# A change to a kernel

A Trainium2 kernel in raw Bass. Each change is traced through the code before it is run; then its result is given, and at the end why.

## The inputs

From the reference program:

~~~python
D_MODEL = 2048
BATCH = 1
SEQ = 512
DEPTH = 1
ATT_HEADS = 8
ATT_QK_DIM = 64
ATT_V_DIM = 2 * ATT_QK_DIM
D_ATT = ATT_HEADS * ATT_V_DIM
D_ATT_QK = ATT_HEADS * 2 * ATT_QK_DIM
Q_BLOCK = 128
D_SSM = D_MODEL // 2
SSM_GROUP = 16
SSM_GROUPS = D_SSM // SSM_GROUP
SSM_STATE = 64
DT_MIN = 1e-3
DT_MAX = 1e-1
IN_SIZES = (D_ATT_QK, D_ATT_QK, D_ATT, D_ATT, D_SSM, D_SSM, D_MODEL, D_MODEL)
N_IN = sum(IN_SIZES)
RMS_EPS = 1e-6
DEPTH_2 = 2
HEAD_DIM = 128
N_HEADS_NA = 6
N_HEADS_DIL = 6
N_HEADS_MEM = 4
W_NA = N_HEADS_NA * HEAD_DIM
W_DIL = N_HEADS_DIL * HEAD_DIM
W_MEM = N_HEADS_MEM * HEAD_DIM
MIX_WIDTH = W_NA + W_DIL + W_MEM
IN_SPLITS = (W_NA,) * 4 + (W_DIL,) * 4 + (W_MEM,) * 2
IN_COLS = sum(IN_SPLITS)
N_MEM = 256
GRID_W = 64
NA_WIN_ROWS = 8
NA_WIN_COLS = 16
NA_QCOL_BLOCK = 16
NA_KCOL_BLOCK = 32
DIL_CONFIGS = ((128, 1), (512, 4), (2048, 16))
ROPE_THETA = 10000.0
EPS = 1e-6
NEG = -1e30
SCALE = HEAD_DIM ** -0.5
_drawn_inputs = setup_inputs
def setup_inputs(seed=0):
    out = dict(first_inputs(seed))
    for name, value in second_inputs(seed + 1).items():
        if name != "x":
            out[name + "_2"] = value
    return out
def setup_inputs(seed=0):
    import zlib
    import numpy as np
    out = dict(_drawn_inputs(seed))
    spreads = {}
    factors = {'ln_gain': 4.833,
     'q_norm_gain': 8.0,
     'k_norm_gain': 8.0,
     'lambda_q1': 8.0,
     'lambda_q2': 3.78,
     'lambda_k2': 5.806,
     'subln_gain': 8.0,
     'ssm_lambda_re': 64.0,
     'ssm_lambda_im': 63.36,
     'ssm_log_dt': 63.264,
     'ssm_b_re': 64.0,
     'ssm_b_im': 64.0,
     'ssm_c_re': 64.0,
     'ssm_c_im': 64.0,
     'ssm_d': 4.272,
     'b_glu': 8.0,
     'norm_g_2': 8.0,
     'na_rpb_2': 8.0,
     'mem_norm_g_2': 8.0,
     'final_g_2': 7.515}
    for name, (base, spread) in spreads.items():
        noise = np.random.default_rng([zlib.crc32(name.encode()), seed]).standard_normal(out[name].shape)
        drawn = base * np.exp(spread * noise) if base else spread * noise
        out[name] = __import__('jax').numpy.asarray(drawn.astype(out[name].dtype))
    for name, factor in factors.items():
        out[name] = (out[name] * factor).astype(out[name].dtype)
    return out
~~~

## The kernel

This version passes the check below. Parts that the changes do not touch are left out, as marked.

~~~python
import math
from contextlib import ExitStack
import concourse.bass as bass
from concourse import mybir
F32 = mybir.dt.float32
F32R = mybir.dt.float32r
ALU = mybir.AluOpType
ACT = mybir.ActivationFunctionType
AXX = mybir.AxisListType.X
P = 128
SEQ = 512
D = 2048
KT = D // P
N_MEM = 256
LAYERS = 2
H_DIFF, H_NA, H_DIL, H_MEM = 8, 6, 6, 4
H_LAYER = H_NA + H_DIL + H_MEM
QB = SEQ // P
SSM_TILES = 8
# ... lines 20 to 23 left out
GRID_W, WIN, KCOLS, QCOLS = 64, 16, 32, 16
ROWS = SEQ // GRID_W
BIAS_J = 48
# ... lines 27 to 30 left out
U_MEM = 0
U_DIFF = U_MEM + LAYERS * 2 * H_MEM
U_SSM = U_DIFF + 4 * H_DIFF
SSM_UNITS = 6
# ... lines 35 to 37 left out
U_OUT = U_PROJ + KT
U_LAYER = U_OUT + KT
LAYER_UNITS = 4 * H_NA + 4 * H_DIL + 2 * H_MEM + KT
# ... lines 41 to 44 left out
R_OUT = R_PROJ + 2 * KT
R_LAYER = R_OUT + KT
# ... lines 47 to 64 left out
def program(nc, w, xT, memT, small, consts, tab, namask, rpb, ssmp, bre, bim, cre, cim, out,
            xs, zs, sgs, ys, mkv):
    ctx = ExitStack()
    with ctx:
        def sb(name, shape, dt=F32):
            return ctx.enter_context(nc.sbuf_tensor(name, shape, dt))
        def sem(name):
            return ctx.enter_context(nc.semaphore(name))
        wraw = sb("wraw", [P, 2, D])
        whi = sb("whi", [P, 2, D], F32R)
        wlo = sb("wlo", [P, 2, D], F32R)
        acth = sb("acth", [P, KT, SEQ], F32R)
        actl = sb("actl", [P, KT, SEQ], F32R)
        big = sb("big", [P, KT, SEQ])
# ... lines 79 to 90 left out
        ident, ones, ones64, rot = (const_of(n) for n in ("ident", "ones", "ones64", "rot"))
# ... lines 92 to 126 left out
        hbuf = pl(4, SEQ)
        ssq = pl(SEQ)
        nrstd = pl(SEQ)
        sq4 = pl(4, SEQ)
# ... lines 131 to 148 left out
        padBC = pl(4, P)
# ... lines 150 to 162 left out
        bank = [ctx.enter_context(nc.psum_tensor(f"bank{i}", [P, SEQ], F32)) for i in range(8)]
        ACC = bank[0:2]
        OUTB = bank[7]
        S_DIFF = {(0, 0): 2, (0, 1): 3, (1, 0): 4, (1, 1): 5, (2, 0): 3, (2, 1): 5, (3, 0): 6, (3, 1): 2}
        T_DIFF = {0: 2, 1: 4, 2: 3, 3: 5}
# ... lines 168 to 170 left out
        acc_ready = sem("acc_ready")
        acc_free = sem("acc_free")
# ... lines 173 to 205 left out
        x_loaded = sem("x_loaded")
        x_saved = sem("x_saved")
        tab_loaded = sem("tab_loaded")
        n_sq = sem("n_sq")
# ... lines 210 to 215 left out
        n_lo = sem("n_lo")
# ... lines 217 to 231 left out
        c_pad = sem("c_pad")
        c_tr = sem("c_tr")
# ... lines 234 to 253 left out
        c_rotd = sem("c_rotd")
        c_xd = sem("c_xd")
        x_ssq = sem("x_ssq")
# ... lines 257 to 262 stand in the diff
            eng.wait_ge(phase, N_ENG * n)
        def diff_head(i, p):
            n = 2 * i + p
            return ("diff", n + 1, n + 1, p, U_DIFF // 2 + 2 * n, n + 8, 0)
        def na_head(l, i, p):
            n = 2 * i + p
            return ("na", H_DIFF + H_LAYER * l + n + 1, H_NA * l + n + 1, p,
                    U_LAYER // 2 + LAYER_UNITS // 2 * l + 2 * n, n, l)
        def dil_head(l, i, p):
            n = 2 * i + p
            return ("dil", H_DIFF + H_LAYER * l + H_NA + n + 1, H_DIL * l + n + 1, p,
                    U_LAYER // 2 + LAYER_UNITS // 2 * l + 2 * H_NA + 2 * n, H_NA + n, l)
        def mem_head(l, i, p):
# ... lines 276 to 296 stand in the diff
            if kind == "mem":
                at = [("q", m, 0), ("g", m, 1)]
# ... lines 299 to 304 stand in the diff
            return t.rearrange("p (c r) -> p r c", r=ROWS)
        def by_row(t):
            return t.rearrange("p (r c) -> p r c", r=ROWS)
        block = ctx.enter_context(nc.Block())
        @block.sync
        def _(sp):
            for s in range(2):
                sp.dma_start(wraw[:, s, :], w[s, :, :]).then_inc(w_loaded[s], 16)
            with sp.Fori(1, N_STREAM // 2) as m:
# ... lines 314 to 317 left out
        @block.tensor
        def _(pe):
            for signal, events in ((s_ready, 4), (t_ready, 4), (v_ready, 1), (o_ready, 1), (d_stat, 2),
# ... lines 321 to 341 stand in the diff
                def ready(a):
                    if a % 4 == 0:
                        pe.wait_ge(sp_lo, base + a // 4 + 1)
                return ready
            def scores(head, b):
                kind, g, hk, p = head[:4]
                if kind == "diff":
# ... lines 349 to 358 left out
                    for c in range(2):
                        half = slice(c * 64, c * 64 + 64)
                        last = pe.matmul(bank[S_DIFF[b, c]][:, 0:width], q_sb[half, p, b * P:(b + 1) * P],
                                         k_sb[half, p, 0:width], start=True, stop=True)
                    last.then_inc(s_ready, 1)
# ... lines 364 to 370 left out
                into = bank[2 + b]
                if kind == "na":
                    k0, n = keys_from(b), ROWS * KCOLS
                    last = pe.matmul(into[:, 0:n], q_sb[:, p, b * P:(b + 1) * P], k_sb[:, p, k0:k0 + n],
                                     start=True, stop=True)
                else:
                    n = SEQ if kind == "dil" else N_MEM
                    last = pe.matmul(into[:, 0:n], q_sb[:, p, b * P:(b + 1) * P], k_sb[:, p, 0:n], start=True, stop=True)
                last.then_inc(s_ready, 1)
            def blocks_of(kind, b):
                return {"diff": b + 1, "dil": QB, "na": 2, "mem": 2}[kind]
            def transposes(head, b):
                kind, g = head[:2]
                pe.wait_ge(p_done, 4 * (g - 1 + CR) + b + 1)
                into = bank[T_DIFF[b] if kind == "diff" else 2 + b]
                slot = (b % 2) * 2 if kind == "diff" else b
                for j in range(blocks_of(kind, b)):
                    last = pe.transpose(into[:, j * P:(j + 1) * P], prob[:, slot, j * P:(j + 1) * P], ident)
                last.then_inc(t_ready, 1)
            def values(head):
# ... lines 391 to 394 left out
                if kind == "na":
                    for b in range(QB):
                        for j in range(2):
                            last = pe.matmul(OUTB[:, b * P:(b + 1) * P], vkey[:, 2 * b + j, :],
                                             probT[:, j, b * P:(b + 1) * P], start=j == 0, stop=j == 1)
                else:
                    n = 2 if kind == "mem" else QB
                    for j in range(n):
                        q0 = j * P if kind == "diff" else 0
                        last = pe.matmul(OUTB[:, q0:], vkey[:, j, :], probT[:, j, q0:], start=j == 0, stop=j == n - 1)
                last.then_inc(o_ready, 1)
            def prepare_qk(head):
                kind, g, hk, p = head[:4]
                if kind == "diff":
                    for j, b in ((0, 4), (1, 2)):
                        pe.wait_ge(d_sq, 2 * (hk - 1 + CR) + j + 1)
                        pe.matmul(bank[b][:, :], ones64, sqbuf[:, j, :], start=True, stop=True).then_inc(d_stat, 1)
                if kind == "dil":
                    for j, (b, t) in enumerate(((4, q_sb), (2, k_sb))):
                        if j == 0:
                            pe.wait_ge(acc_free, units_of(head)[1][3] + 3)
                        pe.matmul(bank[b][:, :], rot, t[:, p, :], start=True, stop=True).then_inc(r_ready, 1)
            def values_by_key(head):
                kind, g, hk, p = head[:4]
                if kind == "mem":
                    pe.wait_ge(kv_loaded, 32 * hk)
                else:
                    pe.wait_ge(acc_free, units_of(head)[2][3] + 3)
                if kind == "na":
                    pe.wait_ge(y_done, g - 1 + CR)
                    for b in range(QB):
                        for j in range(2):
# ... lines 427 to 429 left out
                            last = pe.transpose(bank[6 if n < 4 else 7][:, (n % 4) * P:(n % 4 + 1) * P], keys, ident)
                else:
# ... lines 432 to 457 stand in the diff
                if proj:
                    prepare_qk(proj)
                if attn and attn[0] == "diff":
                    pe.wait_ge(o_sq, attn[2] + CR)
                    pe.matmul(bank[3][:, :], ones, sqbuf[:, 2, :], start=True, stop=True).then_inc(o_stat, 1)
                unit(3)
                if proj:
                    values_by_key(proj)
            def memory_stat():
                for j in range(4):
                    pe.wait_ge(n_sq, j + 1)
                    for a in range(4):
                        last = pe.matmul(bank[2][:, 0:N_MEM], ones, sq4[:, a, 0:N_MEM], start=j + a == 0,
                                         stop=j + a == 6)
                    last.then_inc(n_sq_read, 1)
                pe.wait_ge(n_sq_read, 4)
                pe.sem_inc(n_stat, 1)
            def x_stat():
                pe.wait_ge(x_ssq, 3)
                for a in range(4):
                    last = pe.matmul(bank[3][:, :], ones, hbuf[:, a, :], start=a == 0, stop=a == 3)
                last.then_inc(n_stat, 1)
            def norm_stat(n):
                pe.wait_ge(pool_ssq, KT * (n - 2) + 1)
                pe.matmul(bank[2][:, :], ones, ssq, start=True, stop=True).then_inc(n_stat, 1)
            pe.wait_ge(in_loaded, 48)
# ... lines 484 to 496 stand in the diff
                    pe.wait_ge(c_w, 4 * c + k + 1)
                    for part in range(2):
                        rows = slice(32 * k, 32 * k + 32)
                        last = pe.matmul(bank[2 + 2 * (k % 2) + part][:, :], bcT[rows, part, :], u_sb[rows, :],
                                         start=True, stop=True)
                    last.then_inc(c_bu, 1)
                def outputs_of(k):
# ... lines 504 to 509 left out
                    rows = slice(32 * k, 32 * k + 32)
                    for part in range(2):
# ... lines 512 to 523 stand in the diff
                project(m0 + 1, 0, r0 + 2, ACC[0])
                inputs_of(2)
                project(m0 + 1, 1, r0 + 3, ACC[1])
                outputs_of(0)
                outputs_of(1)
                inputs_of(3)
                project(m0 + 2, 0, r0 + 4, ACC[0])
# ... lines 531 to 536 stand in the diff
                    project((U_GLU + n) // 2, n % 2, R_GLU + 2 * n + j, ACC[j], chunks=range(8 * j, 8 * j + 8),
                            act0=-8 * j, first_of_unit=j == 0, ready=split(0))
            with pe.Fori(0, KT // 2) as i:
                for s in range(2):
                    for j in range(2):
                        project(U_PROJ // 2 + i, s, R_PROJ + 4 * i + 2 * s + j, ACC[j],
                                chunks=range(8 - 8 * j, 16 - 8 * j), first_of_unit=j == 0,
                                ready=split(4 * j))
            with pe.Fori(0, KT // 2) as i:
                for s in range(2):
# ... lines 547 to 557 stand in the diff
            act.sem_inc(go, 1)
            act.sem_inc(acc_free, 2)
            for signal, events in ((e_done, 4), (t_copied, 4), (v_copied, 1), (d_sq, 2), (d_rstd, 2),
# ... lines 561 to 564 left out
            def split_hi(m, s):
                act.wait_ge(w_loaded[s], 16 * m + 16)
                act.activation(whi[:, s, :], wraw[:, s, :], ACT.Copy).then_inc(w_hi, 1)
            def exponentials(head, b):
                kind, g = head[:2]
                act.wait_ge(s_read, 4 * (g - 1 + CR) + b + 1)
                if kind == "diff":
                    for c in range(2):
                        slot, n = (b % 2) * 2 + c, (b + 1) * P
                        last = act.activation(prob[:, slot, 0:n], prob[:, slot, 0:n], ACT.Exp, scale=-1.0,
                                              bias=stats[:, 2 * b + c:2 * b + c + 1],
                                              accum_out=stats[:, 8 + 2 * b + c:9 + 2 * b + c])
                else:
                    n = {"dil": SEQ, "na": ROWS * KCOLS, "mem": N_MEM}[kind]
                    src = bank[2 + b][:, 0:n] if kind == "mem" else prob[:, b, 0:n]
                    last = act.activation(prob[:, b, 0:n], src, ACT.Exp, scale=1.0 if kind == "mem" else -1.0,
                                          bias=stats[:, 2 * b:2 * b + 1], accum_out=stats[:, 8 + 2 * b:9 + 2 * b])
                last.then_inc(e_done, 1)
            def copy_transposes(head, b):
                kind, g = head[:2]
                if b == 0:
                    act.wait_ge(o_ready, g - 1 + CR)
                act.wait_ge(t_ready, 4 * (g - 1 + CR) + b + 1)
                n = {"diff": b + 1, "dil": QB, "na": 2, "mem": 2}[kind]
                src = bank[T_DIFF[b] if kind == "diff" else 2 + b]
                act.activation(probT[:, 0:n, b * P:(b + 1) * P],
                               src[:, 0:n * P].rearrange("p (j q) -> p j q", q=P), ACT.Copy).then_inc(t_copied, 1)
            def take(head, name, r):
# ... lines 593 to 598 left out
                act.wait_ge(acc_ready, r + 1)
                if name == "q":
                    if kind == "diff":
                        act.activation(sqbuf[:, 0, :], src, ACT.Square).then_inc(d_sq, 1)
                    act.activation(tokens(q_sb[:, p, :]), src, ACT.Copy, scale=1.0 if kind == "diff" else SCALE)\
                       .then_inc(acc_free, 1)
                if name == "k":
                    if kind == "diff":
                        act.activation(sqbuf[:, 1, :], src, ACT.Square).then_inc(d_sq, 1)
                    act.activation(tokens(k_sb[:, p, :]), src, ACT.Copy).then_inc(acc_free, 1)
                if name == "v":
                    act.activation(tokens(v_sb), src, ACT.Copy).then_inc(acc_free, 1)
                if name == "g":
# ... lines 612 to 624 stand in the diff
                    act.dma_start(k_sb[:, p, 0:N_MEM], mkv[bass.ds(2 * H_MEM * l + n, 1), :, :]
                                  .rearrange("a p n -> (a p) n")).then_inc(kv_loaded, 16)
                    act.dma_start(v_sb[:, 0:N_MEM], mkv[bass.ds(2 * H_MEM * l + H_MEM + n, 1), :, :]
                                  .rearrange("a p n -> (a p) n")).then_inc(kv_loaded, 16)
                if beside:
                    beside()
                if attn:
                    for b in range(2 if attn[0] == "diff" else QB):
                        exponentials(attn, b)
                if proj and proj[0] == "na":
                    kind, g, hk, p, _, row, l = proj
                    if attn:
                        act.wait_ge(s_read, 4 * (g - 1 + CR))
                    act.dma_start(nbias.rearrange("p a b -> p (a b)"), namask).then_inc(b_loaded, 16)
# ... lines 639 to 654 stand in the diff
                    hk = proj[2]
                    roots += [(d_stat, 2 * (hk - 1 + CR) + j + 1, rstd[:, j, :], bank[b], 64, d_ln,
                               2 * (hk - 1) + j + 1, d_rstd) for j, b in ((0, 4), (1, 2))]
                if attn and attn[0] == "diff":
                    act.wait_ge(o_ready, attn[1] + CR)
                    act.activation(sqbuf[:, 2, :], OUTB[:, :], ACT.Square).then_inc(o_sq, 1)
                    roots.append((o_stat, attn[2] + CR, rstd[:, 2, :], bank[3], P, o_ln, attn[2], o_rstd))
                for stat, count, out_, src, n, logs, _, _ in roots:
                    act.wait_ge(stat, count)
# ... lines 664 to 668 left out
                if proj:
                    kind, g = proj[:2]
                    act.wait_ge(v_ready, g + CR)
                    n = {"diff": 4, "dil": 4, "na": 4, "mem": 2}[kind]
                    if kind == "na":
# ... lines 674 to 687 stand in the diff
                    act.wait_ge(n_h, tiles_before + c + 1)
                    act.activation(acth[:, c, 0:cols], hbuf[:, c % 4, 0:cols], ACT.Copy).then_inc(n_hi, 1)
            def split_big_hi(pairs):
                for dst, src in pairs:
                    act.activation(acth[:, dst:dst + 4, :], big[:, src:src + 4, :], ACT.Copy).then_inc(sp_hi, 1)
# ... lines 693 to 697 left out
            act.dma_start(big[:, :, :], xT).then_inc(x_loaded, 16)
            for j in range(4):
                if j:
                    act.wait_ge(n_sq_read, j)
                act.activation(sq4[:, :, 0:N_MEM], mem_x[:, 4 * j:4 * j + 4, :], ACT.Square).then_inc(n_sq, 1)
            split_hi(0, 0)
# ... lines 704 to 730 stand in the diff
                act.dma_start(braw[:, 0:512], bre).then_inc(c_par, 16)
                act.dma_start(braw[:, 512:1024], bim).then_inc(c_par, 16)
                act.wait_ge(c_par, 48)
# ... lines 734 to 739 left out
            diff_heads(act, step, scan_parameters)
            finish(act, 1)
            act.dma_start(ys, big[:, 8:16, :]).then_inc(ya_saved, 16)
            act.dma_start(craw[:, 0, :, :], cre).then_inc(c_par, 16)
            act.dma_start(craw[:, 1, :, :], cim).then_inc(c_par, 16)
            with act.Fori(0, SSM_TILES) as c:
                m0 = U_SSM // 2 + SSM_UNITS // 2 * c
                r0 = U_SSM + SSM_UNITS * c
                act.wait_ge(c_yg, c + CR)
                act.wait_ge(acc_ready, r0 + 1)
                act.activation(u_sb, ACC[0][:, :], ACT.Copy).then_inc(acc_free, 1)
                split_hi(m0 + 1, 0)
                act.wait_ge(c_tr, c + 1)
                act.activation(bcT[:, :, :], bank[6][:, :].rearrange("p (a b) -> p a b", a=4), ACT.Copy)\
                   .then_inc(c_trc, 1)
                act.wait_ge(acc_ready, r0 + 2)
                act.wait_ge(z_saved, 16 * c + 16)
                act.activation(evt, ACC[1][:, :], ACT.Tanh, scale=0.5)
                act.activation(evz, ACC[1][:, :], ACT.Copy, scale=0.5).then_inc(acc_free, 1)
                split_hi(m0 + 1, 1)
                for j in range(4):
                    mm, s = m0 + 1 + j // 2, j % 2
                    act.wait_ge(acc_ready, r0 + 3 + j)
                    act.wait_ge(g_saved[j % 2], 16 * (2 * c + j // 2) + 16)
                    act.activation(evg[:, j % 2, :], ACC[s][:, :], ACT.Tanh, scale=0.5).then_inc(acc_free, 1)
# ... lines 765 to 791 left out
            for n in range(N_GLU):
                for j in range(2):
# ... lines 794 to 797 left out
                    act.wait_ge(acc_ready, R_GLU + t + 1)
                    act.activation(glut[:, j, :], ACC[j][:, :], ACT.Tanh, scale=0.5, bias=stats[:, 40 + t:41 + t])\
                       .then_inc(acc_free, 1)
# ... lines 801 to 807 left out
            with act.Fori(0, KT // 2) as i:
                for s in range(2):
# ... lines 810 to 815 left out
                    for j in range(2):
                        act.wait_ge(acc_ready, r + j + 1)
                        act.activation(evo[:, j, :], ACC[j][:, :], ACT.Copy).then_inc(acc_free, 1)
                    split_hi(U_PROJ // 2 + i + 1, s)
            def out_phase(m0, r0, o):
                with act.Fori(0, KT // 2) as i:
                    for s in range(2):
                        n = KT * o + 2 * i + s
                        act.wait_ge(acc_ready, r0 + 2 * i + s + 1)
                        act.wait_ge(x_new, n - 1 + 2 * CR)
                        act.activation(evo[:, s, :], ACC[s][:, :], ACT.Copy).then_inc(acc_free, 1)
                        split_hi(m0 + i + 1, s)
# ... lines 828 to 830 left out
                        act.activation(osq[:, s, :], big[:, bass.ds(2 * i + s, 1), :]
                                       .rearrange("p a n -> p (a n)"), ACT.Square).then_inc(x_sq, 1)
# ... lines 833 to 835 left out
            act.wait_ge(sp_lo, 10)
            act.dma_start(big[:, :, :], xT).then_inc(x_loaded, 16)
            out_phase(U_OUT // 2, R_OUT, 0)
# ... lines 839 to 856 stand in the diff
        @block.vector
        def _(dve):
            for signal, events in ((s_read, 4), (p_done, 4), (y_done, 1), (g_done, 1), (d_qk, 2), (r_done, 2),
                                   (c_yg, 1), (c_y1, 1), (pr_done, 1), (x_new, 2), (c_w, 2), (c_xd, 1)):
                dve.sem_inc(signal, events * CR)
            def split_lo(m, s):
                dve.wait_ge(w_hi, 2 * m + s + 1)
                dve.tensor_tensor(wlo[:, s, :], wraw[:, s, :], whi[:, s, :].bitcast(F32), ALU.subtract)\
                   .then_inc(w_lo, 1)
            def carry_waits(b):
                dve.memset(stats[:, 60 + b:61 + b], 0.0)
            def biased(head, b):
                kind, g, hk = head[:3]
                dve.wait_ge(s_ready, 4 * (g - 1 + CR) + b + 1)
                if kind == "diff":
# ... lines 872 to 875 left out
                    for c in range(2):
                        last = dve.tensor_tensor_reduce(
# ... lines 878 to 880 left out
                elif kind == "mem":
                    last = dve.tensor_reduce(stats[:, 2 * b:2 * b + 1], bank[2 + b][:, 0:N_MEM], AXX, ALU.max,
                                             negate=True)
                else:
# ... lines 885 to 895 left out
                    last = dve.tensor_tensor_reduce(
                        out=prob[:, b, 0:n], in0=bank[2 + b][:, 0:n], in1=bias, scale=-1.0, scalar=3.0e38,
                        op0=ALU.add, op1=ALU.min, accum_out=stats[:, 2 * b:2 * b + 1])
                last.then_inc(s_read, 1)
            def normalised(head, b):
# ... lines 901 to 903 left out
                if kind == "diff":
# ... lines 905 to 911 left out
                    dve.scalar_tensor_tensor(prob[:, s0, 0:n], prob[:, s0, 0:n], stats[:, 16 + 2 * b:17 + 2 * b],
                                             prob[:, s1, 0:n], ALU.mult, ALU.add).then_inc(p_done, 1)
# ... lines 914 to 919 left out
            def gate(head):
                kind, g, hk, p = head[:4]
                dve.wait_ge(acc_free, units_of(head)[-1][3] + 3)
                dve.scalar_tensor_tensor(g_sb[:, p, :], gtan, 1.0, graw, ALU.add, ALU.mult).then_inc(g_done, 1)
            def rope(head):
                kind, g, hk, p = head[:4]
                for j, (b, t) in enumerate(((4, q_sb), (2, k_sb))):
# ... lines 927 to 932 left out
                    dve.tensor_tensor(t[:, p, :], t[:, p, :], tmp, ALU.add).then_inc(r_done, 1)
# ... lines 934 to 941 left out
            def gated(head):
                kind, g, hk, p, _, row, _ = head
                dst = big[:, bass.ds(row, 1), :].rearrange("p a n -> p (a n)")
# ... lines 945 to 952 left out
            def gated_diff(head):
                kind, g, hk, p, _, row, _ = head
                dve.wait_ge(o_rstd, hk + CR)
                dve.scalar_tensor_tensor(tmp, OUTB[:, :], gsub, rstd[:, 2, :], ALU.mult, ALU.mult).then_inc(o_normed, 1)
                dve.wait_ge(o_normed, hk)
# ... lines 958 to 964 stand in the diff
                        beside(j)
# ... lines 966 to 971 stand in the diff
                    for b in range(first):
                        biased(attn, b)
                    for b in range(first):
                        normalised(attn, b)
                unit(0)
                if attn:
                    for b in range(first, QB):
                        biased(attn, b)
                    for b in range(first, QB):
                        normalised(attn, b)
                unit(1)
                unit(2)
                if attn and attn[0] != "diff":
                    gated(attn)
                if proj and proj[0] == "diff":
                    normalise_qk(proj)
                if proj and proj[0] == "dil":
                    rope(proj)
                unit(3)
                if attn and attn[0] == "diff":
                    gated_diff(attn)
                if proj:
                    gate(proj)
            def norm_tiles(n, cols, gain, lo_before, x=big):
                dve.wait_ge(n_rstd, 2 * n)
                def rest(c):
                    dve.wait_ge(n_hi, lo_before + c + 1)
                    dve.tensor_tensor(actl[:, c, 0:cols], hbuf[:, c % 4, 0:cols], acth[:, c, 0:cols].bitcast(F32),
                                      ALU.subtract).then_inc(n_lo, 1)
                for c in range(KT):
                    if c >= 4:
                        dve.wait_ge(n_lo, lo_before + c - 3)
                    dve.scalar_tensor_tensor(hbuf[:, c % 4, 0:cols], x[:, c, 0:cols], gain[:, c:c + 1],
                                             nrstd[:, 0:cols], ALU.mult, ALU.mult).then_inc(n_h, 1)
# ... lines 1006 to 1009 left out
            def split_big_lo(pairs, base):
                for j, (dst, src) in enumerate(pairs):
                    dve.wait_ge(sp_hi, base + j + 1)
                    dve.tensor_tensor(actl[:, dst:dst + 4, :], big[:, src:src + 4, :],
                                      acth[:, dst:dst + 4, :].bitcast(F32), ALU.subtract).then_inc(sp_lo, 1)
# ... lines 1015 to 1023 left out
            for j, (a, b) in enumerate((("lq1", "lk1"), ("lq2", "lk2"))):
                chained(dve.tensor_tensor_reduce(out=small_of(a), in0=small_of(a), in1=small_of(b), scale=1.0,
                                                 scalar=0.0, op0=ALU.mult, op1=ALU.add,
                                                 accum_out=stats[:, 56 + j:57 + j]), j + 1)
# ... lines 1028 to 1039 stand in the diff
            chained(dve.tensor_tensor(nlam, stats[:, 59:60], stats[:, 58:59], ALU.subtract), 3)
            chained(dve.tensor_scalar(nlam, nlam, -LAM_INIT, None, ALU.add), 4)
            norm_tiles(2, SEQ, small_of("ln"), KT)
# ... lines 1043 to 1050 left out
            def ts(o, a, s1, o1, s2=None, o2=None):
                ch(dve.tensor_scalar(o, a, s1, s2, o1, o2) if o2 is not None else dve.tensor_scalar(o, a, s1, None, o1))
            def scan_setup(part):
                if part == 0:
# ... lines 1055 to 1137 left out
            with dve.Fori(0, SSM_TILES) as c:
                m0 = U_SSM // 2 + SSM_UNITS // 2 * c
# ... lines 1140 to 1148 left out
                for j, mask in enumerate((gC, gCn)):
                    last = dve.tensor_tensor(padBC[:, 2 + j, :].rearrange("p (g c) -> p g c", g=2),
# ... lines 1151 to 1228 left out
            for n in range(N_GLU):
                for j in range(2):
                    t = 2 * n + j
                    dve.wait_ge(acc_free, R_GLU + t + 3)
# ... lines 1233 to 1242 left out
            with dve.Fori(0, KT // 2) as i:
                for s in range(2):
                    n = 2 * i + s
                    dve.wait_ge(acc_free, R_PROJ + 2 * n + 4)
# ... lines 1247 to 1251 left out
                    dve.tensor_tensor(big[:, bass.ds(2 * i + s, 1), :].rearrange("p a n -> p (a n)"),
                                      evo[:, 0, :], evo[:, 1, :], ALU.add).then_inc(pr_done, 1)
                    split_lo(U_PROJ // 2 + i + 1, s)
            def out_phase(m0, r0, loads):
                with dve.Fori(0, KT // 2) as i:
                    for s in range(2):
                        dve.wait_ge(x_loaded, loads)
                        dve.wait_ge(acc_free, r0 + 2 * i + s + 3)
                        dve.wait_ge(go, 1)
                        xt = big[:, bass.ds(2 * i + s, 1), :].rearrange("p a n -> p (a n)")
                        dve.tensor_tensor(xt, xt, evo[:, s, :], ALU.add).then_inc(x_new, 1)
                        split_lo(m0 + i + 1, s)
            dve.memset(ssq, 0.0).then_inc(ssq_zero, 1)
            split_big_lo(((0, 0), (4, 4), (8, 8), (12, 12)), 6)
            out_phase(U_OUT // 2, R_OUT, 32)
            with dve.Fori(0, LAYERS) as l:
                g0, g1 = SP["norm0"][0], SP["norm1"][1]
                gains = smalls[:, g0:g1].rearrange("p (l c) -> p l c", l=2)[:, bass.ds(l, 1), :]\
                    .rearrange("p a c -> p (a c)")
                dve.wait_ge(n_rstd, 2 * l + 6)
                dve.wait_ge(go, 1)
# ... lines 1273 to 1281 stand in the diff
            dve.wait_ge(n_rstd, 10)
            for c in range(KT):
                dve.scalar_tensor_tensor(big[:, c, :], big[:, c, :], fin[:, c:c + 1], nrstd[:, :], ALU.mult, ALU.mult)\
                   .then_inc(n_h, 1)
        @block.gpsimd
# ... lines 1287 to 1293 stand in the diff
                        last = pool.tensor_tensor(nbias[:, v, :], nbias[:, v, :],
                                                  nraw[:, at * ROWS:(at + KCOLS) * ROWS], ALU.add)
                    last.then_inc(b_done, 1)
            def out_phase(o):
                with pool.Fori(0, KT // 2) as i:
                    for s in range(2):
# ... lines 1300 to 1302 left out
                        pool.tensor_tensor(ssq, ssq, osq[:, s, :], ALU.add).then_inc(pool_ssq, 1)
            finish(pool, 1)
            pool.wait_ge(c_set, 3)
            with pool.Fori(0, SSM_TILES) as c:
                def rotation(k):
# ... lines 1308 to 1333 left out
                    pool.tensor_tensor(e_i, e_i, p_i, ALU.add).then_inc(c_e, 1)
# ... lines 1335 to 1404 left out
def kernel(**inputs):
# ... lines 1406 to 1431 left out
    for c in range(KT):
        cols = slice(c * P, (c + 1) * P)
# ... lines 1434 to 1438 left out
        for heads, parts in ((H_NA, 4), (H_DIL, 4), (H_MEM, 2)):
# ... lines 1440 to 1474 left out
    for qr in range(ROWS):
        for qc in range(QCOLS):
            part = padded[:, ROWS - 1 - qr:2 * ROWS - 1 - qr, QCOLS - 1 - qc:QCOLS - 1 - qc + BIAS_J]
# ... lines 1478 to 1496 left out
~~~

## The check

Each version is built for the chip and then run in the instruction-level simulator with its race detector on. The run must end, and the outputs must be finite and agree with the reference within bounds. A version can fail by a data race, a semaphore race, a deadlock, NaN or inf, wrong values, a read of memory that it has not written, or a refusal by the build. The simulator fills memory that was never written with NaN and refuses most reads of bytes that still belong to an earlier tile.

## Change 1, to the kernel above

~~~diff
--- before.py
+++ after.py
@@ -257,6 +257,7 @@
         gl_1 = sem("gl_1")
         gl_done = sem("gl_done")
         z_loaded = [sem(f"z_loaded{s}") for s in range(2)]
+        X_STAT = 6
         N_ENG = 4
         def finish(eng, n):
             eng.drain().then_inc(phase, 1)
@@ -276,21 +277,21 @@
             n = 2 * i + p
             return ("mem", H_DIFF + H_LAYER * l + H_NA + H_DIL + n + 1, H_MEM * l + n + 1, p,
                     U_LAYER // 2 + LAYER_UNITS // 2 * l + 2 * H_NA + 2 * H_DIL + n, H_NA + H_DIL + n, l)
-        def run_kind(eng, step, make, heads, after):
+        def run_kind(eng, step, make, heads, after, fill=None):
             with eng.Fori(0, heads // 2 - 1) as i:
                 step(make(i, 0), make(i, 1))
                 step(make(i, 1), make(i + 1, 0))
             last = heads // 2 - 1
             step(make(last, 0), make(last, 1))
-            step(make(last, 1), after)
-        def diff_heads(eng, step, beside=None):
+            step(make(last, 1), after, fill=fill)
+        def diff_heads(eng, step, beside=None, fill=None):
             step(None, diff_head(0, 0), beside)
-            run_kind(eng, step, diff_head, H_DIFF, None)
-        def layer_heads(eng, step, l, beside=None):
+            run_kind(eng, step, diff_head, H_DIFF, None, fill)
+        def layer_heads(eng, step, l, beside=None, fill=None):
             step(None, na_head(l, 0, 0), beside)
             run_kind(eng, step, lambda i, p: na_head(l, i, p), H_NA, dil_head(l, 0, 0))
             run_kind(eng, step, lambda i, p: dil_head(l, i, p), H_DIL, mem_head(l, 0, 0))
-            run_kind(eng, step, lambda i, p: mem_head(l, i, p), H_MEM, None)
+            run_kind(eng, step, lambda i, p: mem_head(l, i, p), H_MEM, None, fill)
         def units_of(head):
             kind, _, _, _, m, _, _ = head
             shift = 0 if kind == "diff" else R_LAYER - U_LAYER
@@ -299,6 +300,8 @@
             else:
                 at = [("q", m, 0), ("k", m, 1), ("v", m + 1, 0), ("g", m + 1, 1)]
             return [(name, mm, s, 2 * mm + s + shift) for name, mm, s in at]
+        def blocks_before(attn, proj):
+            return 2 if attn[0] == "diff" or proj and proj[0] != "mem" else QB
         def keys_from(b):
             return ROWS * min(max(b * QCOLS - WIN // 2, 0), GRID_W - KCOLS)
         def by_column(t):
@@ -321,21 +324,24 @@
                                    (o_stat, 1), (c_y, 4)):
                 pe.sem_inc(signal, events * CR)
             def project(m, s, r, into, n_cols=SEQ, chunks=range(KT), act0=0, first_of_unit=True,
-                        ready=None):
-                if first_of_unit:
+                        ready=None, opens=True, closes=True):
+                if first_of_unit and opens:
                     pe.wait_ge(w_lo, 2 * m + s + 1)
-                pe.wait_ge(acc_free, r + 1)
+                if opens:
+                    pe.wait_ge(acc_free, r + 1)
                 chunks = list(chunks)
                 for n, c in enumerate(chunks):
                     wc = slice(c * P, (c + 1) * P)
                     a = act0 + c
                     if ready:
                         ready(a)
-                    pe.matmul(into[:, 0:n_cols], whi[:, s, wc], actl[:, a, 0:n_cols], start=n == 0, stop=False)
+                    pe.matmul(into[:, 0:n_cols], whi[:, s, wc], actl[:, a, 0:n_cols], start=opens and n == 0,
+                              stop=False)
                     pe.matmul(into[:, 0:n_cols], whi[:, s, wc], acth[:, a, 0:n_cols], start=False, stop=False)
                     last = pe.matmul(into[:, 0:n_cols], wlo[:, s, wc], acth[:, a, 0:n_cols], start=False,
-                                     stop=n == len(chunks) - 1)
-                last.then_inc(acc_ready, 1)
+                                     stop=closes and n == len(chunks) - 1)
+                if closes:
+                    last.then_inc(acc_ready, 1)
             def normed(base):
                 return lambda a: pe.wait_ge(n_lo, base + a + 1)
             def split(base):
@@ -432,26 +438,29 @@
                     for j in range(2 if kind == "mem" else QB):
                         last = pe.transpose(bank[6][:, j * P:(j + 1) * P], v_sb[:, j * P:(j + 1) * P], ident)
                 last.then_inc(v_ready, 1)
-            def step(attn, proj, beside=None):
+            def step(attn, proj, beside=None, fill=None):
                 units = units_of(proj) if proj else []
                 def unit(j):
                     if j < len(units):
                         _, m, s, r = units[j]
                         project(m, s, r, ACC[s], ready=beside if j == 0 else None)
+                    elif fill:
+                        fill(j)
+                early = attn and blocks_before(attn, proj)
                 if attn:
                     for b in range(2 if attn[0] == "diff" else QB):
                         scores(attn, b)
                 unit(0)
                 if attn:
-                    transposes(attn, 0)
-                    transposes(attn, 1)
+                    for b in range(early):
+                        transposes(attn, b)
                     if attn[0] == "diff":
                         scores(attn, 2)
                         scores(attn, 3)
                 unit(1)
                 if attn:
-                    transposes(attn, 2)
-                    transposes(attn, 3)
+                    for b in range(early, QB):
+                        transposes(attn, b)
                 unit(2)
                 if attn:
                     values(attn)
@@ -484,13 +493,24 @@
             memory_stat()
             for s in range(2):
                 project(0, s, s, ACC[s], N_MEM, ready=normed(0) if s == 0 else None)
-            x_stat()
-            with pe.Fori(1, LAYERS * H_MEM) as i:
+            with pe.Fori(1, X_STAT) as i:
                 for s in range(2):
                     project(i + U_MEM // 2, s, 2 * i + s, ACC[s], N_MEM)
-            diff_heads(pe, step, normed(KT))
+            x_stat()
+            with pe.Fori(X_STAT, LAYERS * H_MEM) as i:
+                for s in range(2):
+                    project(i + U_MEM // 2, s, 2 * i + s, ACC[s], N_MEM)
+            def scan_start(j):
+                if j < 2:
+                    project(U_SSM // 2, j, U_SSM + j, ACC[j])
+            diff_heads(pe, step, normed(KT), scan_start)
             finish(pe, 1)
-            with pe.Fori(0, SSM_TILES) as c:
+            def b_and_c(c):
+                pe.wait_ge(c_pad, c + 1)
+                for j in range(4):
+                    last = pe.transpose(bank[6][:, j * P:(j + 1) * P], padBC[:, j, :], ident)
+                last.then_inc(c_tr, 1)
+            def scan_tile(c):
                 m0 = U_SSM // 2 + SSM_UNITS // 2 * c
                 r0 = U_SSM + SSM_UNITS * c
                 def inputs_of(k):
@@ -512,12 +532,6 @@
                         last = pe.matmul(OUTB[rows, :], bcT[:, 2 + part, rows], xr[:, k % 2, part, :],
                                          start=part == 0, stop=part == 1)
                     last.then_inc(c_y, 1)
-                project(m0, 0, r0, ACC[0])
-                pe.wait_ge(c_pad, c + 1)
-                for j in range(4):
-                    last = pe.transpose(bank[6][:, j * P:(j + 1) * P], padBC[:, j, :], ident)
-                last.then_inc(c_tr, 1)
-                project(m0, 1, r0 + 1, ACC[1])
                 pe.wait_ge(c_trc, c + 1)
                 inputs_of(0)
                 inputs_of(1)
@@ -531,6 +545,13 @@
                 outputs_of(2)
                 project(m0 + 2, 1, r0 + 5, ACC[1])
                 outputs_of(3)
+            b_and_c(0)
+            with pe.Fori(0, SSM_TILES - 1) as c:
+                scan_tile(c)
+                project(U_SSM // 2 + SSM_UNITS // 2 * (c + 1), 0, U_SSM + SSM_UNITS * (c + 1), ACC[0])
+                b_and_c(c + 1)
+                project(U_SSM // 2 + SSM_UNITS // 2 * (c + 1), 1, U_SSM + SSM_UNITS * (c + 1) + 1, ACC[1])
+            scan_tile(SSM_TILES - 1)
             finish(pe, 2)
             for n in range(N_GLU):
                 for j in range(2):
@@ -547,11 +568,19 @@
                     project(U_OUT // 2 + i, s, R_OUT + 2 * i + s, ACC[s], ready=split(6))
             with pe.Fori(0, LAYERS) as l:
                 norm_stat(l + 3)
-                layer_heads(pe, step, l, normed(KT * l + 2 * KT))
-                with pe.Fori(0, KT // 2) as i:
+                m0 = (U_LAYER + LAYER_UNITS - KT) // 2 + LAYER_UNITS // 2 * l
+                def output(i, s, **part):
+                    m = m0 + i
+                    project(m, s, 2 * m + s + R_LAYER - U_LAYER, ACC[s], ready=split(4 * l + 10), **part)
+                def output_start(j):
+                    if j < 2:
+                        output(0, j, chunks=range(0, 12), closes=False)
+                layer_heads(pe, step, l, normed(KT * l + 2 * KT), output_start)
+                for s in range(2):
+                    output(0, s, chunks=range(12, 16), opens=False)
+                with pe.Fori(1, KT // 2) as i:
                     for s in range(2):
-                        m = (U_LAYER + LAYER_UNITS - KT) // 2 + LAYER_UNITS // 2 * l + i
-                        project(m, s, 2 * m + s + R_LAYER - U_LAYER, ACC[s], ready=split(4 * l + 10))
+                        output(i, s)
             norm_stat(5)
         @block.scalar
         def _(act):
@@ -612,13 +641,15 @@
                     act.wait_ge(g_done, g - 1 + CR)
                     act.activation(gtan, src, ACT.Tanh, scale=0.5)
                     act.activation(graw, src, ACT.Copy, scale=0.5).then_inc(acc_free, 1)
-            def step(attn, proj, beside=None):
+            def step(attn, proj, beside=None, fill=None):
                 units = units_of(proj) if proj else []
                 def unit(j):
                     if j < len(units):
                         name, m, s, r = units[j]
                         take(proj, name, r)
                         split_hi(m + 1, s)
+                    elif fill:
+                        fill(j)
                 if proj and proj[0] == "mem":
                     kind, g, hk, p, _, row, l = proj
                     n = row - (H_NA + H_DIL)
@@ -639,16 +670,17 @@
                     act.dma_start(nraw, rpb[bass.ds(H_NA * l + row, 1), :, :]
                                   .rearrange("a p n -> (a p) n")).then_inc(b_loaded, 16)
                 unit(0)
+                early = attn and blocks_before(attn, proj)
                 if attn:
-                    copy_transposes(attn, 0)
-                    copy_transposes(attn, 1)
+                    for b in range(early):
+                        copy_transposes(attn, b)
                     if attn[0] == "diff":
                         exponentials(attn, 2)
                         exponentials(attn, 3)
                 unit(1)
                 if attn:
-                    copy_transposes(attn, 2)
-                    copy_transposes(attn, 3)
+                    for b in range(early, QB):
+                        copy_transposes(attn, b)
                 unit(2)
                 roots = []
                 if proj and proj[0] == "diff":
@@ -674,14 +706,13 @@
                         act.activation(vkey[:, 4:8, :], OUTB[:, :].rearrange("p (j q) -> p j q", q=P), ACT.Copy)
                     act.activation(vkey[:, 0:n, :], bank[6][:, 0:n * P].rearrange("p (j q) -> p j q", q=P), ACT.Copy)\
                        .then_inc(v_copied, 1)
-            def norm_tail(n, cols, tiles_before, saves=None, stat=bank[2]):
+            def root(n, cols, stat=bank[2]):
                 act.wait_ge(n_stat, n)
                 act.activation(nrstd[:, 0:cols], stat[:, 0:cols], ACT.Ln, scale=1.0 / D, bias=eps_ap)\
                    .then_inc(n_rstd, 1)
                 act.wait_ge(n_rstd, 2 * n - 1)
                 act.activation(nrstd[:, 0:cols], nrstd[:, 0:cols], ACT.Exp, scale=-0.5).then_inc(n_rstd, 1)
-                if tiles_before is None:
-                    return
+            def rounded_tiles(cols, tiles_before, saves=None):
                 for c in range(KT):
                     if saves is not None and c == KT - 1:
                         act.wait_ge(x_saved, saves)
@@ -704,27 +735,35 @@
             act.wait_ge(dve_n, 2)
             act.activation(stats[:, 58:60], stats[:, 56:58], ACT.Exp)
             split_hi(0, 1)
-            norm_tail(1, N_MEM, 0)
-            act.wait_ge(x_loaded, 16)
-            act.wait_ge(n_lo, KT)
-            act.activation(hbuf[:, :, :], big[:, 0:4, :], ACT.Square).then_inc(n_sq, 1)
-            for j in range(1, 4):
-                if j > 1:
-                    act.wait_ge(x_ssq, j - 1)
-                act.activation(sq4[:, :, :], big[:, 4 * j:4 * j + 4, :], ACT.Square).then_inc(n_sq, 1)
-            with act.Fori(0, LAYERS * H_MEM) as i:
+            root(1, N_MEM)
+            rounded_tiles(N_MEM, 0)
+            def memory_results(i):
                 for s in range(2):
                     act.wait_ge(acc_ready, 2 * i + s + 1)
                     act.wait_ge(mkv_saved[s], 16 * i + 16)
                     act.activation(evo[:, s, 0:N_MEM], ACC[s][:, 0:N_MEM], ACT.Copy).then_inc(acc_free, 1)
+                    split_hi(i + 1, s)
                     act.wait_ge(acc_free, 2 * i + s + 3)
                     act.wait_ge(go, 1)
                     act.dma_start(mkv[bass.ds(2 * i + s, 1), :, :].rearrange("a p n -> (a p) n"),
                                   evo[:, s, 0:N_MEM]).then_inc(mkv_saved[s], 16)
-                    split_hi(i + 1, s)
+            for i in range(4):
+                memory_results(i)
+                if i == 0:
+                    act.wait_ge(x_loaded, 16)
+                    act.wait_ge(n_lo, KT)
+                if i > 1:
+                    act.wait_ge(x_ssq, i - 1)
+                act.activation(sq4[:, :, :] if i else hbuf[:, :, :], big[:, 4 * i:4 * i + 4, :], ACT.Square)\
+                   .then_inc(n_sq, 1)
+            with act.Fori(4, X_STAT) as i:
+                memory_results(i)
+            root(2, SEQ, bank[3])
+            with act.Fori(X_STAT, LAYERS * H_MEM) as i:
+                memory_results(i)
             for s in range(2):
                 act.wait_ge(mkv_saved[s], 16 * (LAYERS * H_MEM + 1))
-            norm_tail(2, SEQ, KT, stat=bank[3])
+            rounded_tiles(SEQ, KT)
             def scan_parameters():
                 act.wait_ge(n_lo, 2 * KT)
                 act.dma_start(sc[:, 0:3, :], ssmp.rearrange("p (a b) -> p a b", a=3)).then_inc(c_par, 16)
@@ -839,18 +878,20 @@
             with act.Fori(0, LAYERS) as l:
                 act.wait_ge(x_new, KT * (l + 1) + 2 * CR)
                 act.dma_start(xs, big[:, :, :]).then_inc(x_saved, 16)
-                norm_tail(l + 3, SEQ, KT * l + 2 * KT, saves=16 * l + 16)
+                root(l + 3, SEQ)
+                rounded_tiles(SEQ, KT * l + 2 * KT, saves=16 * l + 16)
                 act.wait_ge(n_lo, KT * l + 3 * KT)
                 act.dma_start(tabs, tab).then_inc(tab_loaded, 16)
-                layer_heads(act, step, l)
-                for j in range(4):
+                def outputs_hi(j):
                     act.wait_ge(y_done, H_DIFF + H_LAYER * l + 4 * j + 4 + CR)
                     split_big_hi(((4 * j, 4 * j),))
+                layer_heads(act, step, l, fill=lambda j: outputs_hi(j) if j < 3 else None)
+                outputs_hi(3)
                 act.wait_ge(sp_lo, 4 * l + 14)
                 act.dma_start(big[:, :, :], xs).then_inc(x_loaded, 16)
                 m = (U_LAYER + LAYER_UNITS - KT) // 2 + LAYER_UNITS // 2 * l
                 out_phase(m, 2 * m + R_LAYER - U_LAYER, l + 1)
-            norm_tail(5, SEQ, None)
+            root(5, SEQ)
             act.wait_ge(n_h, 5 * KT)
             act.dma_start(out, big[:, :, :]).then_inc(out_saved, 16)
             act.wait_ge(out_saved, 16)
@@ -958,7 +999,7 @@
                 dve.wait_ge(go, 1)
                 dve.tensor_tensor(big[:, bass.ds(row, 1), :].rearrange("p a n -> p (a n)"), tmp, g_sb[:, p, :],
                                   ALU.mult).then_inc(y_done, 1)
-            def step(attn, proj, beside=None):
+            def step(attn, proj, beside=None, fill=None):
                 units = units_of(proj) if proj else []
                 def unit(j):
                     if beside:
@@ -966,6 +1007,8 @@
                     if j < len(units):
                         _, m, s, _ = units[j]
                         split_lo(m + 1, s)
+                    elif fill:
+                        fill(j)
                 first = 0
                 if attn:
                     first = 2 if attn[0] == "diff" else QB
@@ -1028,12 +1071,15 @@
             split_lo(0, 0)
             split_lo(0, 1)
             norm_tiles(1, N_MEM, small_of("memn"), 0, mem_x)
-            for j in range(1, 4):
-                dve.wait_ge(n_sq, 4 + j + 1)
-                if j > 1:
-                    dve.wait_ge(x_ssq, j - 1)
-                dve.tensor_tensor(hbuf[:, :, :], hbuf[:, :, :], sq4[:, :, :], ALU.add).then_inc(x_ssq, 1)
-            with dve.Fori(0, LAYERS * H_MEM) as i:
+            for j in range(4):
+                for s in range(2):
+                    split_lo(j + 1, s)
+                if j:
+                    dve.wait_ge(n_sq, 4 + j + 1)
+                    if j > 1:
+                        dve.wait_ge(x_ssq, j - 1)
+                    dve.tensor_tensor(hbuf[:, :, :], hbuf[:, :, :], sq4[:, :, :], ALU.add).then_inc(x_ssq, 1)
+            with dve.Fori(4, LAYERS * H_MEM) as i:
                 for s in range(2):
                     split_lo(i + 1, s)
             dve.wait_ge(n_rstd, 4)
@@ -1273,9 +1319,11 @@
                 dve.tensor_scalar(stats[:, 24:40], gains, 1.0, None, ALU.mult).then_inc(dve_n, 1)
                 dve.wait_ge(dve_n, l + n_ch[0] + 1)
                 norm_tiles(l + 3, SEQ, stats[:, 24:40], KT * l + 2 * KT)
-                layer_heads(dve, step, l)
+                def outputs_lo(j):
+                    split_big_lo(((4 * j, 4 * j),), 4 * l + 10 + j)
+                layer_heads(dve, step, l, fill=lambda j: outputs_lo(j) if j < 3 else None)
+                outputs_lo(3)
                 dve.memset(ssq, 0.0).then_inc(ssq_zero, 1)
-                split_big_lo(((0, 0), (4, 4), (8, 8), (12, 12)), 4 * l + 10)
                 m = (U_LAYER + LAYER_UNITS - KT) // 2 + LAYER_UNITS // 2 * l
                 out_phase(m, 2 * m + R_LAYER - U_LAYER, 16 * l + 48)
             fin = small_of("final")
@@ -1287,7 +1335,7 @@
         def _(pool):
             pool.sem_inc(c_x, 1)
             pool.sem_inc(pool_ssq, 1)
-            def step(attn, proj, beside=None):
+            def step(attn, proj, beside=None, fill=None):
                 if proj and proj[0] == "na":
                     pool.wait_ge(b_loaded, 32 * proj[2])
                     for v, at in enumerate((16, 8, 0)):
~~~

### Trace

1. The diff in order.
- X_STAT = 6 is added.
- run_kind, diff_heads and layer_heads take a `fill`, handed only to the last step of a kind.
- `blocks_before` gives 2 or QB = 4 blocks.
- PE `project` gains `opens`/`closes`, which gate the acc_free and w_lo waits, the start and stop flags, and the acc_ready increment.
- PE `step` calls `fill(j)` where no unit exists and does `early` transposes before unit(1).
- `x_stat` (bank 3, hbuf) moves behind memory trips 1..5.
- The first two scan projections (ACC[0], ACC[1]) move into the last diff step; the scan loop is rotated, with `b_and_c` on bank 6.
- In each layer, PE starts output units 0 and 1 (chunks 0..11) through the fill and ends them with chunks 12..15.
- ACT gets the same `early`/`fill` step; norm_tail splits into `root` and `rounded_tiles`; the squares of x are interleaved with memory results.
- ACT's four split_big_hi become `outputs_hi`: j = 0..2 in the fill, 3 afterwards.
- DVE interleaves split_lo with x_ssq, and `outputs_lo` mirrors outputs_hi. Pool's signature changes.

2. Memory phase: can the interleaving block?
- ACT trip 0 waits acc_ready, rounds weight pair 1, waits n_lo 16, then squares into hbuf (n_sq 5). Trip 1 squares into sq4 (n_sq 6). Trip 2 waits x_ssq 1.
- DVE j = 1 does split_lo(2, s), fed by ACT's trip 1, then waits n_sq 6 and increments x_ssq to 1. ACT trip 3 waits x_ssq 2, which DVE gives after n_sq 7. DVE j = 3 gives 3 after n_sq 8.
- PE runs i = 1..5 and then x_stat with x_ssq >= 3. ACT finishes trips 4 and 5 before `root(2, SEQ, bank[3])`, whose n_stat 2 PE then supplies.
- hbuf is not rewritten before its matmul: DVE's `dve.wait_ge(n_rstd, 4)` follows root 2, which follows n_stat 2.
- split_hi(i + 1, s) comes after acc_ready for the unit that read whi[s]. No cycle here.

3. Scan start inside the last diff step: do weights and ACC slots exist?
- The last diff head has m = U_DIFF//2 + 14, and its units split pairs up to m + 2 = U_DIFF//2 + 16 = U_SSM//2. So w_lo reaches the required 2m + s + 1.
- acc_free needs U_SSM + 1 and U_SSM + 2; the initial 2 plus U_SSM evacuations reach both.
- whi slot 0 is next rewritten by ACT `split_hi(m0 + 1, 0)`, behind `act.wait_ge(acc_ready, r0 + 1)`. The input in acth is the same normalised x that later scan units read.
- finish(pe, 1) still stands ahead of `b_and_c(0)`. For c = 0..6 the order tile, project 0, transposes, project 1 equals the former sequence; tile 7 runs alone at the end with integers. bank 6 is rewritten only after `pe.wait_ge(c_trc, c + 1)` of the tile before. This closes.

4. Moving transposes 2 and 3 too ahead of unit(1) when proj is mem.
- PE waits p_done for b = 0..3. DVE, with first = QB, does all four `normalised` before its unit(0), so nothing there depends on unit(1).
- Transposes for b = 2, 3 write banks 4 and 5, whose scores were consumed before p_done. probT columns are distinct per b, and ACT's b == 0 wait on o_ready covers the previous head's reads.
- PE and ACT compute the same `early`, so t_ready and t_copied keep their order.

5. The last mem step of a layer, l = 0, attn the last mem head, proj None.
- blocks_before gives `False or None`, so QB: early = 4. `units` is empty, so every unit(j) is a fill.
- PE order: scores 0..3; unit(0) = output_start(0); transposes 0..3; unit(1) = output_start(1); values.
- ACT order: exponentials 0..3; unit(0) = outputs_hi(0); copy_transposes 0..3; unit(1) = outputs_hi(1); unit(2) = outputs_hi(2); later outputs_hi(3).
- DVE order: biased and normalised 0..3; unit(0) = outputs_lo(0); unit(1) = outputs_lo(1); unit(2) = outputs_lo(2); gated.

6. Which counts does PE's unit(0) ask for?
- output_start(0) is `output(0, j, chunks=range(0, 12), closes=False)` with `ready=split(4 * l + 10)`. `ready` fires at a % 4 == 0 with `pe.wait_ge(sp_lo, base + a // 4 + 1)`: a = 0 needs 11, a = 4 needs 12, a = 8 needs 13.
- At l = 0, sp_lo is 10 beforehand: `act.wait_ge(sp_lo, 10)` precedes the output phase, and the layer's end waits 4*l + 14, so four increments belong to it.

7. Who brings sp_lo to 12?
- 11 comes from DVE outputs_lo(0), after sp_hi 11 from ACT's outputs_hi(0). Its y_done wait covers four old na heads, so it passes, and PE does chunks 0..3.
- 12 comes from outputs_lo(1), which waits `sp_hi` >= 10 + 1 + 0 + 1 = 12. That is ACT's outputs_hi(1), in ACT's unit(1).
- ACT must first pass copy_transposes(attn, 0): `act.wait_ge(t_ready, 4 * (g - 1 + CR) + b + 1)`. The t_ready start value is 4 * CR and each earlier head adds 4, so this needs this head's first transpose.
- PE issues that transpose only after unit(0), where it stands in a wait for sp_lo 12.

8. Question: could anything break the ring?
- Only split_big_lo is seen to increment sp_lo, and DVE's other printed calls come before or after this step. ACT's copies sit ahead of unit(1) in its own stream and cannot be passed, since a wait on an engine's stream holds what follows.
- The Trainium skill's reordering on TensorE is only an LDWEIGHTS pulled ahead of matmuls in flight; it does not let a later transpose pass a semaphore wait in the sequencer.
- The ring is therefore PE (sp_lo 12) to DVE (sp_hi 12) to ACT (t_ready) to PE, with fixed counts and on any timing.

9. Other places, briefly. The acth overwrite in outputs_hi(0) follows the last g unit's acc_ready, which ACT waited for in the previous step, so it is ordered. Rows 0..11 of big are complete by then, since heads gate in row order na, dil, mem. The split accumulation in ACC[0] and ACC[1], with start only at the first chunk, keeps each group in its own bank.

10. Weighing: the memory phase, the diff heads and the scan trace through. The first layer's last mem step then stalls on every schedule: PE wants three quarters of the split outputs before transposes that ACT must copy before it produces the second quarter. The forecast is that the run stops there with PE, ACT and DVE all waiting.

Verdict before the run: it deadlocks (chance of passing: 4 in 100).

### Result

The version deadlocked.

~~~text
DeadlockException: Deadlock detected!
simulate(): machine quiescent with 34 timeline(s) still parked — deadlock:
  core 0 I-10743: parked on SemWait { wait: SyncWait { sync_type: semaphore, id: 150, ant_name: Some("sp_hi"), wait_mode: sem_ge_reg, wait_value: None, wait_reg: Some("DVE_tmp_10740") }, receive_overhead_ns: 7 }
  core 0 I-11172: parked on SemWait { wait: SyncWait { sync_type: semaphore, id: 103, ant_name: Some("w_lo"), wait_mode: sem_ge_reg, wait_value: None, wait_reg: Some("SP_tmp_61") }, receive_overhead_ns: 0 }
  core 0 I-11485: parked on SemWait { wait: SyncWait { sync_type: semaphore, id: 154, ant_name: Some("ssq_zero"), wait_mode: sem_ge_reg, wait_value: None, wait_reg: Some("Pool_tmp_11129") }, receive_overhead_ns: 8 }
  core 0 I-5811: parked on SemWait { wait: SyncWait { sync_type: semaphore, id: 151, ant_name: Some("sp_lo"), wait_mode: sem_ge_reg, wait_value: None, wait_reg: Some("PE_tmp_5808") }, receive_overhead_ns: 29 }
[cut]
~~~

## Trying a fix

Step 7 found this ring: I-5811 is PE on sp_lo and I-10743 is DVE on sp_hi; the cut text shows no ACT wait. A repair needs all four transposes ahead of the first projection that waits on splits, so the fills move to unit(1) and unit(2).

~~~diff
--- before.py
+++ after.py
@@ -574,6 +574,6 @@
                     project(m, s, 2 * m + s + R_LAYER - U_LAYER, ACC[s], ready=split(4 * l + 10), **part)
                 def output_start(j):
-                    if j < 2:
-                        output(0, j, chunks=range(0, 12), closes=False)
+                    if 0 < j < 3:
+                        output(0, j - 1, chunks=range(0, 12), closes=False)
                 layer_heads(pe, step, l, normed(KT * l + 2 * KT), output_start)
                 for s in range(2):
~~~

With early equal to QB, PE issues every transpose before unit(1). ACT can then copy them and run outputs_hi(1) and outputs_hi(2), and DVE brings sp_lo to 13 before gated, with no need of values. Both projections remain ahead of values and keep their ACC order. The remaining risk is a later fault that the stall hid, in the split accumulation or in the waits of the output phase; the printed counts there agree. Chance of passing: 88 in 100.

The patched version passed the check.

The pass confirms that the ring is gone in both layers with this placement; the patched version was not run on a chip. The patch cures the fault but gives up PE's projection work between `scores` and the transposes; both early starts remain. "A repair needs all four transposes ahead" is too strong: ACT and DVE could instead make the first three splits before ACT's `copy_transposes`.

## Why change 1 failed

The rule that decides the case is from the code: an engine's stream stops at its wait, so early work must not wait on a count that another engine brings only behind a signal which the waiting engine issues later. Before the change PE's output units and ACT's four `split_big_hi` stood after `layer_heads`, so no transpose lay between them. The Trainium skill's page on debugging hangs lists unsatisfiable semaphore waits as a cause, so a chip would hang too (not run).

The trace in hindsight. The forecast was right. Steps 7 and 8 decided it, and both hold. The counts recompute from the printed bases. The patched version passed without altering the parts that steps 2 to 4 cleared, which agrees with those steps. The layer and ACT's member of the ring come from the code, as the message names neither. Step 8's statement about `sp_lo` covers printed lines and is worded so. The trace named no second fault.

To carry over. When work of a later phase is started inside an earlier step, list for each engine in order every count the early work waits on, and check that none is produced behind a wait for something the waiting engine issues only afterwards.
